# A change to a kernel

A Trainium2 kernel in Tile. Each change is traced through the code before it is run; then its result is given, and at the end why.

## The inputs

From the reference program:

~~~python
D_MODEL = 1024
BATCH = 1
SEQ = 256
DEPTH = 1
N_MIXERS = 3
GRID_W = 64
DEEPNORM_ALPHA = (2 * DEPTH) ** 0.25
DEEPNORM_BETA = (8 * DEPTH) ** -0.25
LN_EPS = 1e-5
GLA_HEADS = 4
GLA_KEY_DIM = D_MODEL // 2
GLA_VAL_DIM = D_MODEL
GLA_HEAD_K = GLA_KEY_DIM // GLA_HEADS
GLA_HEAD_V = GLA_VAL_DIM // GLA_HEADS
GLA_GATE_RANK = 16
GLA_TAU = 16.0
GLA_CHUNK = 64
GLA_NORM_EPS = 1e-6
GLA_IN_WIDTH = 2 * GLA_KEY_DIM + 2 * GLA_VAL_DIM + 2 * GLA_GATE_RANK
HYENA_ORDER = 2
HYENA_POS_EMB = 33
HYENA_FILTER_HIDDEN = 64
HYENA_DECAY_TARGET = 1e-2
HYENA_FAST_DECAY = 0.3
HYENA_SLOW_DECAY = 1.5
HYENA_WINDOW_SHIFT = 0.05
HYENA_FILTER_INIT = 0.05
NA_HEAD_DIM = 32
NA_HEADS = D_MODEL // NA_HEAD_DIM
NA_WIN_ROWS = 8
NA_WIN_COLS = 16
NA_QUERY_COLS = 16
NA_BAND_COLS = NA_WIN_COLS + NA_QUERY_COLS
N_EXPERTS = 32
TOP_K = 4
MOE_D_FF = D_MODEL
SWIGLU_ALPHA = 1.702
SWIGLU_LIMIT = 7.0
N_GLA_LAYERS = len(range(0, DEPTH, N_MIXERS))
N_NA_LAYERS = len(range(2, DEPTH, N_MIXERS))
~~~

The reference program's inputs, by name, type and shape:

~~~text
x: float32 [1, 256, 1024]
ln1_g: float32 [1, 1024]
ln1_b: float32 [1, 1024]
ln2_g: float32 [1, 1024]
ln2_b: float32 [1, 1024]
gla_w_in: float32 [1, 1024, 3104]
gla_gate_w2: float32 [1, 2, 16, 512]
gla_gate_b: float32 [1, 2, 512]
gla_norm_g: float32 [1, 256]
gla_w_out: float32 [1, 1024, 1024]
hy_w_in: float32 [0, 1024, 3072]
hy_b_in: float32 [0, 3072]
hy_conv_w: float32 [0, 3, 3072]
hy_conv_b: float32 [0, 3072]
hy_ffn_w1: float32 [0, 33, 64]
hy_ffn_b1: float32 [0, 64]
hy_sin_freq: float32 [0, 2, 64]
hy_ffn_w2: float32 [0, 64, 64]
hy_ffn_b2: float32 [0, 64]
hy_ffn_w3: float32 [0, 64, 4096]
hy_filt_bias: float32 [0, 2, 1024]
hy_w_out: float32 [0, 1024, 1024]
hy_b_out: float32 [0, 1024]
na_w_in: float32 [0, 1024, 3072]
na_b_in: float32 [0, 3072]
na_rpb: float32 [0, 32, 15, 31]
na_w_out: float32 [0, 1024, 1024]
na_b_out: float32 [0, 1024]
moe_router_w: float32 [1, 1024, 32]
moe_router_b: float32 [1, 32]
moe_w_gu: float32 [1, 32, 1024, 2048]
moe_b_gu: float32 [1, 32, 2048]
moe_w_down: float32 [1, 32, 1024, 1024]
moe_b_down: float32 [1, 32, 1024]
~~~

## The kernel

This version passes the check below.

~~~python
import concourse.bass as bass
import concourse.tile as tile
from concourse import mybir
from concourse._compat import with_exitstack
F32 = mybir.dt.float32
BF = mybir.dt.bfloat16
F32R = mybir.dt.float32r
I32 = mybir.dt.int32
U32 = mybir.dt.uint32
U8 = mybir.dt.uint8
AF = mybir.ActivationFunctionType
OP = mybir.AluOpType
AX = mybir.AxisListType
L, D, P = 256, 1024, 128
H, DK, DV = 4, 128, 256
NE, TOPK, CAP = 32, 4, 64
WIN = 3104
ALPHA = 2.0 ** 0.25
NSLOT = 23
NCH = 12
@with_exitstack
def encoder_kernel(ctx, tc, x, ln1_g, ln1_b, ln2_g, ln2_b, w_in, gate_w2, gate_b, norm_g, w_out,
                   router_w, router_b, w_gu, b_gu, w_down, b_down, out):
    nc = tc.nc
    dve, act, pe, pool, sync = nc.vector, nc.scalar, nc.tensor, nc.gpsimd, nc.sync
    ring = ctx.enter_context(tc.tile_pool(name="ring", bufs=1))
    fixed = ctx.enter_context(tc.tile_pool(name="fixed", bufs=1))
    work = ctx.enter_context(tc.tile_pool(name="work", bufs=2))
    psum = ctx.enter_context(tc.tile_pool(name="psum", bufs=1, space=bass.MemoryType.PSUM))
    dpool = ctx.enter_context(tc.tile_pool(name="dpool", bufs=1, space=bass.MemoryType.DRAM))
    ctx.enter_context(tc.manual_schedule())
    def slot(i, name, shape=(P, 2048), dt=F32):
        return ring.tile(list(shape), dt, name=name, tag=f"s{i}")
    def keep(shape, name, dt=F32, tag=None):
        return fixed.tile(list(shape), dt, name=name, **({"tag": tag} if tag else {}))
    def bank(i, name, shape=(P, 512), dt=F32):
        return psum.tile(list(shape), dt, name=name, tag=f"b{i}")
    def dram(t, off, ap):
        return bass.AP(tensor=t.tensor, offset=t.offset + off, ap=ap)
    def mm(o, l, r, start, stop):
        pe.matmul(o, l, r, start=start, stop=stop, skip_group_check=True)
    def mm3(o, lh, ll, rh, rl, start, stop):
        mm(o, lh, rh, start, False)
        mm(o, lh, rl, False, False)
        mm(o, ll, rh, False, stop)
    def cleave(src, hi, lo, eng):
        act.activation(hi, src, AF.Copy)
        eng.tensor_sub(lo, src, hi.bitcast(F32))
    def cleave_w(src, sh, sl, name, eng):
        hi, lo = (slot(i, name + p, (P, 2, 1024), F32R) for i, p in ((sh, "h"), (sl, "l")))
        cleave(src, hi, lo, eng)
        return hi, lo
    def copy(i, o, a):
        if i:
            act.activation(o, a, AF.Copy)
        else:
            dve.tensor_copy(o, a)
    order = [3, 18, 20, 6, 11, 7, 9, 4, 19, 13, 14, 21, 22, 2, 15, 5, 17, 12, 8, 16, 10, 1, 0]
    chunks = {}
    nload = [0]
    def weight(s, name, e, c, last=False):
        if last and c >= 8:
            t = slot(s, name, (P, 4, 512))
            h, j = divmod(c - 8, 2)
            n = 1 + (c == 11)
            for i in range(n):
                m = 4 // n
                sync.dma_start(t[:, i * m:(i + 1) * m, :],
                               dram(w_down, e * D * D + (j * 4 + i * m) * P * D + h * 512,
                                    [[D, P], [P * D, m], [1, 512]]))
            return t
        if c < 8:
            t = slot(s, name, (P, 2 * D))
            src = dram(w_gu, 0, [[2 * D, P], [1, 2 * D]])
            o = c * P * 2 * D
            big = D * 2 * D
        else:
            t = slot(s, name, (P, 2, D))
            src = dram(w_down, 0, [[D, P], [P * D, 2], [1, D]])
            o = (c - 8) * 2 * P * D
            big = D * D
        src = bass.AP(tensor=src.tensor, offset=src.offset + o + e * big, ap=[list(a) for a in src.ap])
        sync.dma_start(t, src)
        return t
    def next_slot():
        order.append(order.pop(0))
        return order[-1]
    late = {}
    def load_next():
        i = nload[0]
        if i == NCH * (NE - 5) and "ln2" not in late:
            if "rows" in late:
                late["ln2"] = slot(order.pop(0), "ln2", (P, 2, D))
                return
            late["rows"] = rows = slot(order.pop(0), "rows", (2, D))
            act.dma_start(rows[0:1], dram(ln2_g, 0, [[D, 1], [1, D]]))
            act.dma_start(rows[1:2], dram(ln2_b, 0, [[D, 1], [1, D]]))
        elif i < NCH * NE:
            chunks[i] = weight(next_slot(), f"w{i}", i // NCH, i % NCH, i // NCH == NE - 1)
            nload[0] += 1
    xs = slot(0, "xs", (P, 2, D))
    for t in range(2):
        for c in range(2):
            sync.dma_start(xs[:, t, c * 512:(c + 1) * 512], dram(x, t * P * D + c * 512, [[D, P], [1, 512]]))
    mis = slot(1, "mis")
    wgl = mis[:, 0:256].rearrange("p (k c) -> p k c", k=8)
    rw = mis[:, 256:512].rearrange("p (k c) -> p k c", k=8)
    ngb = mis[:, 768:1024]
    glow = mis[:33, 1024:1280]
    rbb = mis[:, 1536:1568]
    sum10 = mis[:, 1632:1696]
    lnT = keep((P, 16), "lnT")
    lnr = mis[:16, 1712:1840]
    sync.dma_start(wgl, dram(w_in, 3072, [[WIN, P], [P * WIN, 8], [1, 32]]))
    wgf = keep((P, 256), "wgf")
    wg = wgf.rearrange("p (k c) -> p k c", k=8)
    gT = wgf[:NE, :]
    c10 = keep((P, 2 * NE), "c10")
    sg = keep((P, 3, D), "sg", tag="xp")
    w2p = sg[:33, 2, :].rearrange("p (d c) -> p d c", d=2)
    pool.memset(w2p, 0.0)
    pool.memset(glow[32:33], 1.0)
    for d in range(2):
        act.dma_start(w2p[d * 16:(d + 1) * 16, d, :], dram(gate_w2, d * 16 * 512, [[512, 16], [1, 512]]))
    act.dma_start(w2p[32:33], dram(gate_b, 0, [[1024, 1], [512, 2], [1, 512]]))
    def load_in(ss, col, name):
        ts = []
        for c in range(4):
            t = slot(ss[c], f"{name}{c}", (P, 2, 1024))
            sync.dma_start(t, dram(w_in, 2 * c * P * WIN + col, [[WIN, P], [P * WIN, 2], [1, 1024]]))
            ts.append(t)
        return ts
    wqk = load_in((2, 3, 4, 5), 0, "wqk")
    sync.dma_start(ngb, dram(norm_g, 0, [[0, P], [1, DV]]))
    sync.dma_start(rw, dram(router_w, 0, [[NE, P], [P * NE, 8], [1, NE]]))
    sync.dma_start(rbb, dram(router_b, 0, [[0, P], [1, NE]]))
    sync.dma_start(lnr[0:8], dram(ln1_g, 0, [[P, 8], [1, P]]))
    sync.dma_start(lnr[8:16], dram(ln1_b, 0, [[P, 8], [1, P]]))
    wv = load_in((6, 7, 8, 9), 1024, "wv")
    ints = slot(19, "ints", (P, 10, P), I32)
    ji, jp, xor = (ints[:, i, :] for i in range(3))
    pool.iota(ji, pattern=[[1, P]], base=0, channel_multiplier=0)
    pool.iota(jp, pattern=[[0, P]], base=0, channel_multiplier=1)
    ident = keep((P, P), "ident")
    dve.tensor_tensor(ident, ji, jp, op=OP.is_equal)
    dve.tensor_tensor(xor, ji, jp, op=OP.bitwise_xor)
    alphai = work.tile([P, P], F32, name="alphai", tag="w")
    dve.tensor_scalar(alphai, ident, ALPHA, None, op0=OP.mult)
    tri = keep((P, P), "tri", BF)
    dve.tensor_tensor(tri, jp, ji, op=OP.is_lt)
    masks = keep((P, 7, P), "masks", U8, tag="wT")
    for i in range(7):
        mk = ints[:, 3 + i, :]
        dve.tensor_scalar(mk, xor, 1 << i, None, op0=OP.bitwise_and)
        pool.tensor_copy(masks[:, i, :], mk)
    ones = keep((P, P), "ones", BF)
    pool.memset(ones, 1.0)
    onesf = keep((P, P), "onesf")
    pool.memset(onesf, 1.0)
    iota32 = keep((P, NE), "iota32", U32)
    pool.iota(iota32, pattern=[[1, NE]], base=0, channel_multiplier=0)
    slots2 = keep((P, 2, CAP), "slots2")
    pool.iota(slots2, pattern=[[0, 2], [1, CAP]], base=1, channel_multiplier=0,
              allow_small_or_imprecise_dtypes=True)
    sel = keep((96, NE), "sel", BF)
    for r in range(3):
        dve.tensor_copy(sel[r * 32:(r + 1) * 32, :], ident[r * 32:(r + 1) * 32, r * 32:(r + 1) * 32])
    eps = keep((P, 2), "eps")
    pool.memset(eps[:, 0:1], 1e-6)
    pool.memset(eps[:, 1:2], 1e-5)
    dummy = keep((P, 1), "dummy")
    def preload(f):
        act.activation(dummy, eps[:, 0:1], f)
    wgs = slot(21, "wgs", (P, 2, 8, 32), F32R)
    wgs = (wgs[:, 0], wgs[:, 1])
    xT = (slot(10, "xTh", (P, 8, L), F32R), slot(22, "xTl", (P, 8, L), F32R))
    n = 0
    for t in range(2):
        for kk in range(2):
            pb = bank(n % 4, "pxT")
            for k in range(4):
                pe.transpose(pb[:, k * P:(k + 1) * P], xs[:, t, (kk * 4 + k) * P:(kk * 4 + k + 1) * P], ident)
            hi, lo = (v[:, kk * 4:kk * 4 + 4, t * P:(t + 1) * P] for v in xT)
            cleave(pb.rearrange("p (k t) -> p k t", k=4), hi, lo, dve)
            n += 1
            if n == 1:
                cleave(wgl, wgs[0], wgs[1], pool)
    pg = bank(4, "pglow")
    for k in range(8):
        mm3(pg[:32, :L], wgs[0][:, k, :], wgs[1][:, k, :], xT[0][:, k, :], xT[1][:, k, :], k == 0, k == 7)
    dve.tensor_copy(glow[:32], pg[:32, :L])
    wqk[0] = cleave_w(wqk[0], 16, 19, "wqk0", pool)
    A = slot(11, "A", (P, 2, H, L))
    na = slot(12, "na", (P, 4, 512))
    av = A.rearrange("p d (a h) t -> p (d a) (h t)", a=2)
    def gate_logits():
        for i in range(4):
            d, hh = divmod(i, 2)
            pb = bank(i, "plog")
            for h in range(2):
                hd = hh * 2 + h
                mm(pb[:, h * L:(h + 1) * L], w2p[:, d, hd * DK:(hd + 1) * DK], glow, True, True)
            dve.tensor_scalar(av[:, i, :], pb, 0.0, None, op0=OP.min)
            dve.scalar_tensor_tensor(na[:, i, :], av[:, i, :], 2.0, pb, op0=OP.mult, op1=OP.subtract)
        wqk[1] = cleave_w(wqk[1], 17, 2, "wqk1", dve)
        for i in range(4):
            act.activation(na[:, i, :], na[:, i, :], AF.Exp)
            if i == 1:
                wqk[2] = cleave_w(wqk[2], 18, 3, "wqk2", pool)
        wqk[3] = cleave_w(wqk[3], 20, 4, "wqk3", dve)
        for i in range(4):
            act.activation(na[:, i, :], na[:, i, :], AF.Ln, bias=1.0)
            dve.tensor_sub(av[:, i, :], av[:, i, :], na[:, i, :])
        for i in range(4):
            act.activation(av[:, i, :], av[:, i, :], AF.Exp, scale=1.0 / 16.0)
    QT = slot(13, "QT", (P, 2, H, L))
    KT = slot(14, "KT", (P, 2, H, L))
    KQ = slot(15, "KQ", (P, 2, H, L))
    scale = DK ** -0.5
    gate_logits()
    pqk = [bank(4 + h, "pqk") for h in range(H)]
    for c in range(4):
        hi, lo = wqk[c]
        for h in range(H):
            for j in range(2):
                cs = slice(j * 512 + h * DK, j * 512 + (h + 1) * DK)
                for kk in range(2):
                    k = 2 * c + kk
                    mm3(pqk[h][:, j * L:(j + 1) * L], hi[:, kk, cs], lo[:, kk, cs], xT[0][:, k, :], xT[1][:, k, :],
                        j == 0 and k == 0, k == 7)
        if c == 1:
            pt = bank(0, "plnT")
            pe.transpose(pt[:, :16], lnr, ident[:16, :16])
            dve.tensor_copy(lnT, pt[:, :16])
            dve.tensor_mul(wg, rw, lnT[:, 0:8][:, :, None].to_broadcast([P, 8, NE]))
            dve.tensor_reduce(sum10[:, :NE], wg.rearrange("p k e -> p e k"), axis=AX.X, op=OP.add)
            dve.tensor_mul(rw, rw, lnT[:, 8:16][:, :, None].to_broadcast([P, 8, NE]))
            dve.tensor_reduce(sum10[:, NE:], rw.rearrange("p k e -> p e k"), axis=AX.X, op=OP.add)
        if c == 2:
            pt = bank(1, "pc10")
            mm(pt[:, :64], onesf, sum10, True, True)
            dve.tensor_copy(c10, pt[:, :64])
            dve.tensor_add(c10[:, NE:], c10[:, NE:], rbb)
    steps = []
    def step(eng):
        i = len(steps)
        t = slot((16, 5, 17)[i % 3], f"step{i}", (P, 2, 1024), F32R)
        cleave((wv + wog)[i // 2][:, i % 2, :], t[:, 0], t[:, 1], eng)
        steps.append(t)
    wog = []
    step(dve)
    step(dve)
    for h in range(H):
        pb = pqk[h]
        act.activation(KQ[:, 1, h, :], pb[:, :L], AF.Copy, scale=scale)
        act.activation(KQ[:, 0, h, :], pb[:, L:], AF.Copy)
        dve.tensor_copy(KT[:, 0, h, :], pb[:, L:])
        pool.tensor_copy(KT[:, 1, h, :], KQ[:, 0, h, :])
        for j, d in ((0, 1), (1, 0)):
            dve.tensor_mul(QT[:, j, h, :], KQ[:, 1, h, :], A[:, d, h, :])
    step(dve)
    wog = load_in((19, 21, 2, 12), 2048, "wog")
    bg = slot(4, "bg", (96, 2 * D))
    bp = keep((96, 2 * D), "bp", BF)
    for r in range(3):
        sync.dma_start(bg[r * 32:(r + 1) * 32, :], dram(b_gu, 0, [[2 * D, NE], [1, 2 * D]]))
    for _ in range(4):
        load_next()
    bias_rows = [slice(64, 96), slice(32, 64), slice(64, 96)]
    def bias_sub(i):
        q = bias_rows[i]
        pool.tensor_sub(bg[q], bg[q], bp[q])
    def bias_copy(i):
        q = bias_rows[i]
        act.activation(bp[q], bg[q], AF.Copy)
    vob = (0, 1, 6, 7)
    pvo = {}
    def proj(i):
        k = i % 8
        hi, lo = steps[i][:, 0], steps[i][:, 1]
        for b in range(4):
            t, nn = divmod(b, 2)
            cs = slice(nn * 512, (nn + 1) * 512)
            ts = slice(t * P, (t + 1) * P)
            if k == 0:
                pvo[b] = bank(vob[b], "pvo")
            pb = pvo[b]
            mm3(pb, xT[0][:, k, ts], xT[1][:, k, ts], hi[:, cs], lo[:, cs], k == 0, k == 7)
            if i == 7:
                act.activation(vv[0][:, t, cs], pb, AF.Copy)
            elif i == 15:
                sgs = sg[:, t, cs]
                act.activation(sgs, pb, AF.Sigmoid)
                dve.tensor_mul(sgs, sgs, pb)
                pool.tensor_mul(sgs.rearrange("p (h v) -> p h v", h=2),
                                sgs.rearrange("p (h v) -> p h v", h=2),
                                ngb[:, None, :].to_broadcast([P, 2, DV]))
    AT = [keep((P, H, 2, P), f"AT{i}", tag=f"sw{i}") for i in range(2)]
    TT = [A, sg[:, 2, :].rearrange("p (d h m) -> p d h m", d=2, h=H)]
    tts = keep((P, D), "tts", tag="ya")
    off = 0
    for lev in range(2, 8):
        w = 2 * H * (L >> lev)
        TT.append(tts[:, off:off + w].rearrange("p (d h m) -> p d h m", d=2, h=H))
        off += w
    def qview(h, half, b):
        base = QT[:, 0, h, half * P:(half + 1) * P]
        ap = [list(base.ap[0]), [2 * b, P // (2 * b)], [H * L + b, 2]]
        if b > 1:
            ap.append([1, b])
        return bass.AP(tensor=base.tensor, offset=base.offset, ap=ap)
    scb = {}
    def score_level(lev):
        for hh in range(2):
            pb = bank(2 + (2 * (lev + 1) + hh) % 4, "psc")
            scb[lev, hh] = pb
            for h in range(2):
                hd = hh * 2 + h
                for half in range(2):
                    o = pb[:, (h * 2 + half) * P:(h * 2 + half + 1) * P]
                    kk = KQ[:, 0, hd, half * P:(half + 1) * P]
                    mm(o, kk, KQ[:, 1, hd, half * P:(half + 1) * P] if lev < 0 else qview(hd, half, 1 << lev),
                       True, True)
    def score_store(lev):
        for hh in range(2):
            dst = AT[0][:, hh * 2:hh * 2 + 2].rearrange("p h a t -> p (h a) t")
            src = scb[lev, hh].rearrange("p (a t) -> p a t", a=4)
            if lev < 0:
                dve.tensor_copy(dst, src)
            else:
                dve.copy_predicated(dst, masks[:, lev:lev + 1, :].to_broadcast([P, 4, P]), src)
    def advance(lev):
        b = 1 << lev
        tv = TT[lev].rearrange("p d h (m s) -> p d (h m) s", s=2)
        g = H * L // (2 * b)
        def decay(T, j, s, d):
            v = T[:, j].rearrange("p h (m s r) -> p (h m) s r", s=2, r=b)[:, :, s, :]
            dve.tensor_mul(v, v, tv[:, d, :, 1 - s:2 - s].to_broadcast([P, g, b]))
        for j in range(2):
            decay(KT, j, j, j)
        if lev < 6:
            for j in range(2):
                kv, kc = (T.rearrange("p h (m s r) -> p (h m) s r", s=2, r=2 * b)[:, :, j, :]
                          for T in (KT[:, j], KQ[:, 0]))
                act.activation(kc, kv, AF.Copy)
        decay(QT, 1, 1, 0)
        decay(QT, 0, 0, 1)
        t2 = TT[lev + 1].rearrange("p d h m -> p d (h m)")
        dve.tensor_mul(t2, tv[:, :, :, 0], tv[:, :, :, 1])
        score_store(lev)
    wo = []
    def load_wo(s):
        c = len(wo)
        t = slot(s, f"wo{c}", (P, 4, 512))
        sync.dma_start(t, dram(w_out, (c % 2) * 4 * P * D + (c // 2) * 512, [[D, P], [P * D, 4], [1, 512]]))
        wo.append(t)
    wos = []
    def step_wo(s, eng):
        i = len(wos)
        t = slot(s, f"wos{i}", (P, 2, 2, 512), F32R)
        cleave(wo[i // 2][:, i % 2 * 2:i % 2 * 2 + 2, :], t[:, 0], t[:, 1], eng)
        wos.append(t)
    vv = []
    score_level(-1)
    score_store(-1)
    for lev in range(7):
        score_level(lev)
        advance(lev)
        if lev == 0:
            load_next()
        proj(2 * lev)
        step(dve)
        if lev == 1:
            bias_copy(0)
            bias_sub(2)
        proj(2 * lev + 1)
        if lev < 6:
            step(dve)
        if lev == 0:
            act.activation(bp, bg, AF.Copy)
            bias_sub(0)
            bias_sub(1)
        elif lev < 3:
            bias_copy(lev)
        if lev == 1:
            vv.append(slot(8, "vv", (P, 2, D)))
        elif lev == 4:
            load_wo(21)
        elif lev == 5:
            load_wo(2)
        elif lev < 6:
            load_next()
            if lev == 2:
                load_next()
    step_wo(5, pool)
    load_wo(15)
    for jt in range(2):
        pb = bank(2 + jt, "poff")
        for h in range(H):
            js, is_ = slice(jt * P, (jt + 1) * P), slice((1 - jt) * P, (2 - jt) * P)
            mm(pb[:, h * P:(h + 1) * P], KT[:, jt, h, js], QT[:, 1 - jt, h, is_], True, True)
        copy(jt, AT[1][:, :, jt, :], pb.rearrange("p (h t) -> p h t", h=H))
    load_next()
    load_next()
    preload(AF.Sigmoid)
    proj(14)
    load_wo(12)
    step_wo(17, pool)
    proj(15)
    preload(AF.Sqrt)
    ss = work.tile([P, 2, H], F32, name="ss", bufs=1)
    rstd = work.tile([P, 2, H], F32, name="rstd", bufs=1)
    o2 = sg
    junk = keep((P, DV), "junk", tag="ya")
    o2T = [slot(i, f"o2T{i}", (P, 2, 4, L), F32R) for i in (8, 1)]
    po = {}
    def values(t, hh):
        pb = bank(4 - t * 2 + hh, "po")
        hs = slice(hh * 2, hh * 2 + 2)
        for h in range(2):
            hd = hh * 2 + h
            for jt in range(2):
                lhs = AT[0][:, hd, t, :] if jt == t else AT[1][:, hd, jt, :]
                mm(pb[:, h * DV:(h + 1) * DV], lhs, vv[0][:, jt, hd * DV:(hd + 1) * DV], jt == 0, jt == 1)
        for h in range(2):
            hd = hh * 2 + h
            act.activation(junk, pb[:, h * DV:(h + 1) * DV], AF.Square, accum_out=ss[:, t, hd:hd + 1])
        act.activation(rstd[:, t, hs], ss[:, t, hs], AF.Sqrt, scale=1.0 / DV, bias=eps[:, 0:1])
        dve.reciprocal(rstd[:, t, hs], rstd[:, t, hs])
        for h in range(2):
            hd = hh * 2 + h
            cs = slice(hd * DV, (hd + 1) * DV)
            dve.scalar_tensor_tensor(o2[:, t, cs], pb[:, h * DV:(h + 1) * DV], rstd[:, t, hd:hd + 1], sg[:, t, cs],
                                     op0=OP.mult, op1=OP.mult)
    def turn_o(t, kk):
        pb = bank(6 + kk, "poT")
        for k in range(4):
            kb = kk * 4 + k
            pe.transpose(pb[:, k * P:(k + 1) * P], o2[:, t, kb * P:(kb + 1) * P], ident)
        hi, lo = (o2T[kk][:, i, :, t * P:(t + 1) * P] for i in range(2))
        cleave(pb.rearrange("p (k t) -> p k t", k=4), hi, lo, dve)
    values(0, 0)
    step_wo(16, dve)
    values(0, 1)
    values(1, 0)
    turn_o(0, 0)
    turn_o(0, 1)
    step_wo(10, dve)
    values(1, 1)
    zT = keep((P, 8, P), "zT", tag="sw0")
    ln1 = (keep((P, D), "ln1g", tag="sw1"), keep((P, D), "ln1b", tag="ya"))
    act.dma_start(ln1[0], dram(ln1_g, 0, [[0, P], [1, D]]))
    act.dma_start(ln1[1], dram(ln1_b, 0, [[0, P], [1, D]]))
    ph = {}
    def out_proj(t, nn, k0=0, k1=8):
        if k0 == 0:
            ph[t, nn] = bank(((0, 1), (2, 3))[t][nn], "ph")
        for k in range(k0, k1):
            w = wos[nn * 4 + k // 2][:, :, k % 2, :]
            o = o2T[k // 4][:, :, k % 4, t * P:(t + 1) * P]
            mm3(ph[t, nn], o[:, 0], o[:, 1], w[:, 0], w[:, 1], k == 0, k == 7)
    xp = keep((P, 2, 3, D), "xp", BF, tag="xp")
    lnst = work.tile([P, 2, 2, 6], F32, name="lnst", bufs=1)
    mv = work.tile([P, 2, 2], F32, name="mv", bufs=1)
    rs = work.tile([P, 2], F32, name="rs", bufs=1)
    sd = work.tile([P, 2], F32, name="sd", bufs=1)
    posp = keep((P, 2, NE), "posp")
    gate = keep((P, 2, NE), "gate")
    mask = keep((P, 2, NE), "mask", BF)
    eqs = keep((P, 2, TOPK, NE), "eqs", tag="wT")
    dfs = work.tile([P, 2, TOPK], F32, name="dfs", bufs=1)
    exs = work.tile([P, 2, TOPK], F32, name="exs", bufs=1)
    sm = work.tile([P, 2], F32, name="sm", bufs=1)
    lg = work.tile([P, 2, NE], F32, name="lg", bufs=1)
    pl = []
    def residual(t, nn, n=1):
        w = 512 // n
        for i in range(n):
            cs = slice(nn * 512 + i * w, nn * 512 + (i + 1) * w)
            dve.scalar_tensor_tensor(xs[:, t, cs], xs[:, t, cs], ALPHA, ph[t, nn][:, i * w:(i + 1) * w],
                                     op0=OP.mult, op1=OP.add)
        dve.bn_stats(lnst[:, t, nn, :], xs[:, t, nn * 512:(nn + 1) * 512])
    def turn_z(t, nn, n=1):
        pb = bank(6 + nn, "pzT")
        for i in range(n):
            ks = range(i * 4 // n, (i + 1) * 4 // n)
            for k in ks:
                kb = nn * 4 + k
                pe.transpose(pb[:, k * P:(k + 1) * P], xs[:, t, kb * P:(kb + 1) * P], ident)
            act.activation(zT[:, nn * 4 + ks[0]:nn * 4 + ks[-1] + 1, :],
                           pb[:, ks[0] * P:(ks[-1] + 1) * P].rearrange("p (k t) -> p k t", k=len(ks)), AF.Copy)
    def stats(t):
        dve.bn_aggr(mv[:, t, :], lnst[:, t])
        act.activation(sd[:, t:t + 1], mv[:, t, 1:2], AF.Sqrt, bias=eps[:, 1:2])
        dve.tensor_scalar(lg[:, t, :], c10[:, :NE], mv[:, t, 0:1], None, op0=OP.mult)
    def inverse(t):
        dve.reciprocal(rs[:, t:t + 1], sd[:, t:t + 1])
        dve.scalar_tensor_tensor(lg[:, t, :], c10[:, NE:], sd[:, t:t + 1], lg[:, t, :], op0=OP.mult, op1=OP.subtract)
    def router(t, k0, k1):
        if not pl:
            pl.append(bank(0, "plg"))
        if t and len(pl) == 1:
            pl.append(bank(2, "plg"))
        for k in range(k0, k1):
            mm(pl[t][:, :NE], zT[:, k, :], wg[:, k, :], k == 0, k == 7)
    def normed(t, nn, nb=None):
        cs = slice(nn * 512, (nn + 1) * 512)
        if nb is None:
            dve.tensor_scalar(xs[:, t, cs], xs[:, t, cs], mv[:, t, 0:1], rs[:, t:t + 1], op0=OP.subtract, op1=OP.mult)
        else:
            act.activation(xs[:, t, cs], xs[:, t, cs], AF.Identity, scale=rs[:, t:t + 1], bias=nb)
    def first_part(t, nn):
        cs = slice(nn * 512, (nn + 1) * 512)
        act.activation(xp[:, t, 0, cs], xs[:, t, cs], AF.Copy)
    rests = [keep((P, D), "rest", tag="bdn"), zT.rearrange("p k t -> p (k t)")]
    def part(t, nn, i, eng=pool):
        cs = slice(nn * 512, (nn + 1) * 512)
        rest = rests[t][:, cs]
        if i == 0:
            eng.tensor_sub(rest, xs[:, t, cs], xp[:, t, 0, cs])
        elif i == 1:
            act.activation(xp[:, t, 1, cs], rest, AF.Copy)
        else:
            eng.tensor_sub(xp[:, t, 2, cs], rest, xp[:, t, 1, cs])
    mx = work.tile([P, 2, 8], F32, name="mx", bufs=1)
    mi = work.tile([P, 2, 8], U32, name="mi", bufs=1)
    oh0 = work.tile([P, 2, CAP], BF, name="oh")
    pp = []
    def top(t):
        dve.tensor_add(lg[:, t, :], lg[:, t, :], pl[t][:, :NE])
        dve.max(mx[:, t, :], lg[:, t, :])
        dve.max_index(mi[:, t, :], mx[:, t, :], lg[:, t, :])
        dve.tensor_tensor(eqs[:, t], iota32[:, None, :].to_broadcast([P, TOPK, NE]),
                          mi[:, t, :TOPK, None].to_broadcast([P, TOPK, NE]), op=OP.is_equal)
        with nc.allow_low_precision(reason="0 or 1"):
            dve.tensor_reduce(mask[:, t, :], eqs[:, t].rearrange("p k e -> p e k"), axis=AX.X, op=OP.add)
        if t == 0:
            pp.append(bank(1, "ppos"))
            mm(pp[0][:, :NE], tri, mask[:, 0, :], True, True)
            mm(pp[0][:, NE:2 * NE], ones, mask[:, 0, :], False, False)
        else:
            mm(pp[0][:, NE:2 * NE], tri, mask[:, 1, :], False, True)
    def places():
        dve.scalar_tensor_tensor(posp.rearrange("p t e -> p (t e)"), pp[0][:, :2 * NE], 1.0,
                                 mask.rearrange("p t e -> p (t e)"), op0=OP.add, op1=OP.mult)
        dve.tensor_tensor(oh0, slots2, posp[:, :, 0:1].to_broadcast([P, 2, CAP]), op=OP.is_equal)
    px0 = []
    def gather0(i):
        if not px0:
            px0.extend(bank(6 + kk, "pxg") for kk in range(2))
        for kk in range(2):
            for t in range(2):
                for k in range(4):
                    mm(px0[kk][:, k * CAP:(k + 1) * CAP], xp[:, t, i, (kk * 4 + k) * P:(kk * 4 + k + 1) * P],
                       oh0[:, t, :], t == 0 and i == 0 and k == 0, t == 1 and i == 2)
    def gates():
        dve.tensor_sub(dfs, mx[:, :, :TOPK], mx[:, :, 0:1].to_broadcast([P, 2, TOPK]))
        for t in range(2):
            act.activation(exs[:, t], dfs[:, t], AF.Exp, scale=rs[:, t:t + 1], accum_out=sm[:, t:t + 1])
        dve.reciprocal(sm, sm)
        dve.tensor_mul(exs, exs, sm[:, :, None].to_broadcast([P, 2, TOPK]))
        for t in range(2):
            dve.tensor_mul(eqs[:, t], eqs[:, t], exs[:, t, :, None].to_broadcast([P, TOPK, NE]))
        dve.tensor_reduce(gate, eqs.rearrange("p t k e -> p t e k"), axis=AX.X, op=OP.add)
    def bias_mm(pgl, e):
        for c in range(4):
            mm(pgl[c // 2][(c % 2) * 64:(c % 2) * 64 + 64, :], sel[:, e:e + 1].to_broadcast([96, CAP]),
               bp[:, c * 512:(c + 1) * 512], True, False)
    acc = {}
    def start_acc(t, nn):
        acc[t * 2 + nn] = bank(t * 2 + nn, "acc")
        mm(acc[t * 2 + nn], alphai, rests[0][:, nn * 512:(nn + 1) * 512], True, False)
    def affine(t, nn):
        cs = slice(nn * 512, (nn + 1) * 512)
        r = rests[0][:, cs]
        dve.tensor_add(r, xp[:, t, 0, cs], xp[:, t, 1, cs])
        dve.tensor_add(r, r, xp[:, t, 2, cs])
        dve.tensor_mul(r, r, ln1[0][:, cs])
        dve.tensor_add(r, r, ln1[1][:, cs])
    out_proj(0, 0, 0, 4)
    turn_o(1, 0)
    turn_o(1, 1)
    out_proj(0, 0, 4, 6)
    out_proj(1, 0, 0, 2)
    step_wo(5, pool)
    out_proj(1, 0, 2, 4)
    step_wo(17, dve)
    out_proj(1, 0, 4, 6)
    step_wo(16, dve)
    out_proj(0, 0, 6, 8)
    residual(0, 0)
    out_proj(1, 0, 6, 8)
    residual(1, 0)
    step_wo(10, pool)
    out_proj(0, 1, 0, 2)
    turn_z(0, 0)
    out_proj(1, 1, 0, 2)
    router(0, 0, 4)
    out_proj(0, 1, 2, 4)
    turn_z(1, 0)
    out_proj(1, 1, 2, 4)
    router(1, 0, 4)
    out_proj(0, 1, 4, 8)
    residual(0, 1)
    stats(0)
    out_proj(1, 1, 4, 6)
    turn_z(0, 1)
    inverse(0)
    normed(0, 0)
    first_part(0, 0)
    part(0, 0, 0)
    normed(0, 1)
    first_part(0, 1)
    part(0, 1, 0)
    out_proj(1, 1, 6, 8)
    residual(1, 1, 2)
    router(0, 4, 8)
    turn_z(1, 1, 2)
    stats(1)
    pgu0 = [bank(4 + i, f"pgu{i}") for i in range(2)]
    bias_mm(pgu0, 0)
    router(1, 4, 8)
    part(0, 0, 1)
    part(0, 0, 2)
    part(0, 1, 1)
    top(0)
    inverse(1)
    nb1 = work.tile([P, 1], F32, name="nb1", bufs=1)
    dve.scalar_tensor_tensor(nb1, mv[:, 1, 0:1], -1.0, rs[:, 1:2], op0=OP.mult, op1=OP.mult)
    normed(1, 0)
    normed(1, 1, nb1)
    first_part(1, 0)
    first_part(1, 1)
    part(1, 0, 0)
    top(1)
    places()
    part(1, 1, 0, dve)
    part(0, 1, 2)
    part(1, 0, 1)
    part(1, 1, 1)
    part(1, 0, 2, dve)
    part(1, 1, 2, dve)
    for i in range(3):
        gather0(i)
    sx = keep((P, 2, 512), "sx", tag="sw0")
    xgf = sx[:, 0, :]
    xg = xgf.rearrange("p (k s) -> p k s", k=8)
    tmp = {}
    def open_tiles():
        tmp["g"] = keep((P, 2, 512), "gl", tag="sw1")
        tmp["ya"] = keep((P, 2, 512), "ya", tag="ya")
        tmp["bdn"] = keep((NE, D), "bdn", tag="bdn")
        act.dma_start(tmp["bdn"], dram(b_down, 0, [[D, NE], [1, D]]))
    wT = keep((P, L), "wT", tag="wT")
    turn = [0]
    def misc(name):
        turn[0] ^= 1
        return bank(6 + turn[0], name)
    def scaled(pbs, xg):
        for h in range(2):
            o, i = xg[:, h * 4:h * 4 + 4, :], pbs[h].rearrange("p (k s) -> p k s", k=4)
            g, b = (lnT[:, j * 8 + h * 4:j * 8 + h * 4 + 4][:, :, None].to_broadcast([P, 4, CAP]) for j in range(2))
            dve.tensor_mul(o, i, g)
            dve.tensor_add(o, o, b)
    def gather(pcol, xg):
        oh = work.tile([P, 2, CAP], BF, name="oh")
        for t in range(2):
            dve.tensor_scalar(oh[:, t, :], slots2[:, 0, :], pcol(t), None, op0=OP.is_equal)
        pb = misc("pxg")
        for k in range(8):
            for i in range(6):
                mm(pb[:, k * CAP:(k + 1) * CAP], xp[:, i // 3, i % 3, k * P:(k + 1) * P], oh[:, i // 3, :],
                   i == 0, i == 5)
        return lambda: scaled((pb[:, :4 * CAP], pb[:, 4 * CAP:]), xg)
    def combine_w(pcol, gcol):
        pb = misc("pW")
        for t in range(2):
            w = work.tile([P, 2, CAP], F32, name="w", tag="w")
            dve.tensor_scalar(w, slots2, pcol(t), gcol(t), op0=OP.is_equal, op1=OP.mult)
            pe.transpose(pb[:, t * P:(t + 1) * P], w.rearrange("p a s -> p (a s)"), ident)
        return lambda: act.activation(wT, pb[:, :L], AF.Copy)
    def first_product(chunk, xg, pgl, bias, after=None, between=None):
        if not pgl:
            pgl = [bank(4 + i, f"pgu{i}") for i in range(2)]
            bias(pgl)
        for k in range(8):
            w = chunk(k)
            for c in range(4):
                mm(pgl[c // 2][(c % 2) * 64:(c % 2) * 64 + 64, :], xg[:, k, :], w[:, c * 512:(c + 1) * 512],
                   False, k == 7)
            if after:
                after()
            if between:
                between(k)
        return pgl
    def swiglu(pgl, fill, post=()):
        g, l, s, aT = tmp["g"][:, 0, :], tmp["g"][:, 1, :], sx[:, 1, :], tmp["ya"][:, 1, :]
        dve.tensor_scalar(g, pgl[0], 7.0, None, op0=OP.min)
        act.activation(s, g, AF.Sigmoid, scale=1.702)
        dve.tensor_scalar(l, pgl[1], 7.0, -7.0, op0=OP.min, op1=OP.max)
        dve.scalar_tensor_tensor(l, l, 1.0, g, op0=OP.add, op1=OP.mult)
        for f in fill:
            f()
        pb = misc("paT")
        for c in range(4):
            if c % 2 == 0:
                cs = slice(c * P, (c + 2) * P)
                dve.tensor_mul(s[:, cs], l[:, cs], s[:, cs])
            pe.transpose(pb[:, c * P:(c + 1) * P], s[:, c * P:(c + 1) * P], ident)
        act.activation(aT, pb, AF.Copy)
        for f in post:
            f()
    def second_product(chunk, after=None):
        y, aT = tmp["ya"][:, 0, :], tmp["ya"][:, 1, :]
        py = misc("py")
        for c in range(4):
            w = chunk(8 + c)
            for j in range(2):
                kk = 2 * c + j
                a0 = (kk % 4) * P + (kk // 4) * CAP
                for h in range(2):
                    mm(py[h * 64:(h + 1) * 64, :], aT[:, a0:a0 + CAP], w[:, j, h * 512:(h + 1) * 512],
                       kk == 0, kk == 7)
            if after:
                after()
        act.activation(y, py, AF.Copy)
    def last_expert(pgl, chunk, after):
        g, l, s, aT = tmp["g"][:, 0, :], tmp["g"][:, 1, :], sx[:, 1, :], tmp["ya"][:, 1, :]
        ys = (tmp["ya"][:, 0, :], xgf)
        pb = misc("paT")
        py = {}
        def turn(i):
            h = slice(i * 256, (i + 1) * 256)
            dve.tensor_scalar(g[:, h], pgl[0][:, h], 7.0, None, op0=OP.min)
            act.activation(s[:, h], g[:, h], AF.Sigmoid, scale=1.702)
            dve.tensor_scalar(l[:, h], pgl[1][:, h], 7.0, -7.0, op0=OP.min, op1=OP.max)
            dve.scalar_tensor_tensor(l[:, h], l[:, h], 1.0, g[:, h], op0=OP.add, op1=OP.mult)
            dve.tensor_mul(s[:, h], l[:, h], s[:, h])
            for c in (2 * i, 2 * i + 1):
                pe.transpose(pb[:, c * P:(c + 1) * P], s[:, c * P:(c + 1) * P], ident)
            act.activation(aT[:, h], pb[:, h], AF.Copy)
        def quarter(h, c, i):
            w = chunk(8 + 2 * h + c)
            for j in (2 * i, 2 * i + 1):
                a0 = j * P + c * CAP
                mm(py[h][(j % 2) * 64:(j % 2) * 64 + 64, :], aT[:, a0:a0 + CAP], w[:, j, :],
                   c == 0 and i == 0, c == 1 and i == 1)
        def spill(h):
            for t in range(2):
                mm(acc[t * 2 + h], wT[:, t * P:(t + 1) * P], ys[h], False, True)
            after(h)
        turn(0)
        py[0] = misc("py")
        quarter(0, 0, 0)
        turn(1)
        preload(AF.Sqrt)
        quarter(0, 1, 0)
        quarter(0, 0, 1)
        quarter(0, 1, 1)
        act.activation(ys[0], py[0], AF.Copy)
        py[1] = misc("py")
        quarter(1, 0, 0)
        quarter(1, 0, 1)
        spill(0)
        quarter(1, 1, 0)
        quarter(1, 1, 1)
        act.activation(ys[1], py[1], AF.Copy)
        spill(1)
    def scatter(last=False):
        y = tmp["ya"][:, 0, :]
        for t in range(2):
            for h in range(2):
                mm(acc[t * 2 + h], wT[h * 64:(h + 1) * 64, t * P:(t + 1) * P], y[h * 64:(h + 1) * 64, :], False, last)
    def pcol(e):
        return lambda t: posp[:, t, e:e + 1]
    def gcol(e):
        return lambda t: gate[:, t, e:e + 1]
    while nload[0] < NSLOT:
        load_next()
    scaled([pb[:, :4 * CAP] for pb in px0], xg)
    cnt = keep((1, 8), "cnt", I32)
    def overflow():
        hold = order[:4]
        many = nc.values_load(cnt[0:1, 0:1], min_val=0, max_val=L)
        with tc.If(many > CAP):
            cols = dpool.tile([2, 2, P, NE], F32, name="cols")
            for j, src in ((0, posp), (1, gate)):
                for t in range(2):
                    sync.dma_start(cols[j, t], src[:, t, :])
            with tc.For_i(0, NE, 1) as e:
                pg = work.tile([P, 2, 2], F32, name="pg", bufs=1)
                row = slot(hold[2], "row", (1, 2 * D))
                with nc.allow_non_contiguous_dma(reason="a column"):
                    for j in range(2):
                        for t in range(2):
                            base = cols[j, t]
                            sync.dma_start(pg[:, j, t:t + 1],
                                           bass.AP(tensor=base.tensor, offset=base.offset + e, ap=[[NE, P], [1, 1]]))
                sync.dma_start(row, bass.AP(tensor=b_gu.tensor, offset=b_gu.offset + e * (2 * D),
                                            ap=[[2 * D, 1], [1, 2 * D]]))
                for r in range(1, L // CAP):
                    dve.tensor_scalar(pg[:, 0, :], pg[:, 0, :], float(CAP), None, op0=OP.subtract)
                    p_, g_ = (lambda t: pg[:, 0, t:t + 1]), (lambda t: pg[:, 1, t:t + 1])
                    xo = slot(hold[3], "xo", (P, 8, CAP))
                    gather(p_, xo)()
                    combine_w(p_, g_)()
                    def chunk(c):
                        return weight(hold[c % 2], f"o{r}_{c}", e, c)
                    def bias_row(pgl):
                        for c in range(4):
                            mm(pgl[c // 2][(c % 2) * 64:(c % 2) * 64 + 64, :], onesf[0:1, :CAP],
                               row[:, c * 512:(c + 1) * 512], True, False)
                    pgl = first_product(chunk, xo, None, bias_row)
                    swiglu(pgl, [])
                    second_product(chunk)
                    scatter()
    e_over = NE - 2
    pending = False
    for e in range(NE):
        fill, post = [], []
        end = e == NE - 1
        def early(k):
            if k == 4:
                combine_w(pcol(e), gcol(e))()
        def first(k):
            if 2 <= k < 6:
                start_acc(*divmod(k - 2, 2))
            if k < 4:
                affine(*divmod(k, 2))
            elif k == 4:
                gates()
                preload(AF.Sigmoid)
        pgl = first_product(lambda c: chunks[NCH * e + c], xg, None if e else pgu0, lambda pgl: bias_mm(pgl, e), load_next,
                            early if end else first if e == 0 else None)
        if end:
            break
        if pending:
            scatter()
        if e == 0:
            open_tiles()
        if e == 1:
            for t in range(2):
                pt = misc("pgT")
                pe.transpose(pt[:NE, :P], gate[:, t, :], ident)
                act.activation(gT[:, t * P:(t + 1) * P], pt[:NE, :P], AF.Copy)
            pc = misc("pcnt")
            for t in range(2):
                mm(pc[:1, :NE], ones[:, :1], mask[:, t, :], t == 0, t == 1)
            cmax = keep((1, 8), "cmax")
            dve.max(cmax, pc[:1, :NE])
            dve.tensor_copy(cnt, cmax)
        if e == 2:
            for t in range(2):
                for nn in range(2):
                    mm(acc[t * 2 + nn], gT[:, t * P:(t + 1) * P], tmp["bdn"][:, nn * 512:(nn + 1) * 512], False, False)
        fill.append(combine_w(pcol(e), gcol(e)))
        post.append(gather(pcol(e + 1), xg))
        swiglu(pgl, fill, post)
        second_product(lambda c: chunks[NCH * e + c], load_next)
        if e == e_over:
            scatter()
            overflow()
        pending = e != e_over
        if e == NE - 3:
            rows, ln2 = late["rows"], late["ln2"]
            for j in range(2):
                for c in range(2):
                    pb = misc("pln2")
                    mm(pb, ident[0:2, j:j + 1].to_broadcast([2, P]), rows[:, c * 512:(c + 1) * 512], True, True)
                    act.activation(ln2[:, j, c * 512:(c + 1) * 512], pb, AF.Copy)
    st2 = work.tile([P, 2, 2, 6], F32, name="st2", bufs=1)
    mv2 = work.tile([P, 2, 2], F32, name="mv2", bufs=1)
    rs2 = work.tile([P, 2], F32, name="rs2", bufs=1)
    nb2 = work.tile([P, 1], F32, name="nb2", bufs=1)
    z = slot(next_slot(), "z", (P, 2, D))
    halves = [slice(0, 512), slice(512, 1024)]
    def stats2(h):
        for t in range(2):
            dve.bn_stats(st2[:, t, h, :], acc[t * 2 + h])
            if h:
                dve.bn_aggr(mv2[:, t, :], st2[:, t])
                act.activation(rs2[:, t:t + 1], mv2[:, t, 1:2], AF.Sqrt, bias=eps[:, 1:2])
    def store(t, a, b):
        sync.dma_start(dram(out, t * P * D + a, [[D, P], [1, b - a]]), z[:, t, a:b])
    def spread(t, h):
        dve.scalar_tensor_tensor(z[:, t, halves[h]], acc[t * 2 + h], mv2[:, t, 0:1], ln2[:, 0, halves[h]],
                                 op0=OP.subtract, op1=OP.mult)
    def shift(t, h):
        dve.scalar_tensor_tensor(z[:, t, halves[h]], z[:, t, halves[h]], rs2[:, t:t + 1], ln2[:, 1, halves[h]],
                                 op0=OP.mult, op1=OP.add)
    last_expert(pgl, lambda c: chunks[NCH * (NE - 1) + c], stats2)
    dve.reciprocal(rs2, rs2)
    dve.scalar_tensor_tensor(nb2, mv2[:, 1, 0:1], -1.0, rs2[:, 1:2], op0=OP.mult, op1=OP.mult)
    zh = z[:, 1, halves[1]]
    act.activation(zh, acc[3], AF.Identity, scale=rs2[:, 1:2], bias=nb2)
    pool.tensor_mul(zh, zh, ln2[:, 0, halves[1]])
    pool.tensor_add(zh, zh, ln2[:, 1, halves[1]])
    for t, h in ((0, 0), (0, 1), (1, 0)):
        spread(t, h)
        shift(t, h)
        store(t, h * 512, h * 512 + 512)
    store(1, 512, D)
_INS = ['x', 'ln1_g', 'ln1_b', 'ln2_g', 'ln2_b', 'gla_w_in', 'gla_gate_w2', 'gla_gate_b', 'gla_norm_g',
        'gla_w_out', 'moe_router_w', 'moe_router_b', 'moe_w_gu', 'moe_b_gu', 'moe_w_down', 'moe_b_down']
_OUT = (1, L, D)
def kernel(**inputs):
    import numpy as _np
    import concourse.bacc as _bacc
    from concourse.bass_utils import run_bass_kernel_spmd as _run
    nc = _bacc.Bacc("TRN2", target_bir_lowering=False, num_devices=1, dynamic_dma_scratch_size=64)
    arrays, args = {}, []
    for name in _INS:
        a = _np.ascontiguousarray(inputs[name])
        arrays[f"in_{name}_dram"] = a
        args.append(nc.dram_tensor(f"in_{name}_dram", a.shape, mybir.dt.from_np(a.dtype), kind="ExternalInput").ap())
    args.append(nc.dram_tensor("out_0_dram", _OUT, F32, kind="ExternalOutput").ap())
    with tile.TileContext(nc) as tc:
        encoder_kernel(tc, *args)
    r = _run(nc, [arrays], core_ids=[0])
    return r.results[0]["out_0_dram"]
~~~

## The check

Each version is built for the chip and then run in the instruction-level simulator with its race detector on. The run must end, and the outputs must be finite and agree with the reference within bounds. A version can fail by a data race, a semaphore race, a deadlock, NaN or inf, wrong values, a read of memory that it has not written, or a refusal by the build. The simulator fills memory that was never written with NaN and refuses most reads of bytes that still belong to an earlier tile. Tile gives a tile its slot at its first write; tiles of one tag take their slots in the order in which the code first writes them, while other ready work may be reordered; a deadlock over slots is found when the kernel is built. The race detector takes semaphore waits and drains, with what follows from them, as order. Queue order serves between TensorE's matmuls and transposes, except in the row-tile case below; on another engine it does not order a compute instruction's write after an earlier compute instruction's read, whatever the distance. It also counts as data races, when nothing orders them, two engines on one PSUM bank and 32-partition quadrant, reads included; two matmuls from different row tiles of one tiling mode into one bank and quadrant; and two Pool instructions in which different Q7 cores both read or both write the same 16 partitions, the cores being counted from each operand's start partition. A wait on an engine's compute instruction covers its earlier compute instructions. Most reads of SBUF or PSUM bytes last written under another tensor's name are refused, padding included.

## Change 1, to the kernel above

~~~diff
--- before.py
+++ after.py
@@ -651,7 +651,7 @@
         tmp["ya"] = keep((P, 2, 512), "ya", tag="ya")
         tmp["bdn"] = keep((NE, D), "bdn", tag="bdn")
         act.dma_start(tmp["bdn"], dram(b_down, 0, [[D, NE], [1, D]]))
-    wT = keep((P, L), "wT", tag="wT")
+    wTs = [keep((P, L), "wT", tag="wT"), wgf]
     turn = [0]
     def misc(name):
         turn[0] ^= 1
@@ -672,7 +672,7 @@
                 mm(pb[:, k * CAP:(k + 1) * CAP], xp[:, i // 3, i % 3, k * P:(k + 1) * P], oh[:, i // 3, :],
                    i == 0, i == 5)
         return lambda: scaled((pb[:, :4 * CAP], pb[:, 4 * CAP:]), xg)
-    def combine_w(pcol, gcol):
+    def combine_w(pcol, gcol, wT):
         pb = misc("pW")
         for t in range(2):
             w = work.tile([P, 2, CAP], F32, name="w", tag="w")
@@ -693,14 +693,12 @@
             if between:
                 between(k)
         return pgl
-    def swiglu(pgl, fill, post=()):
-        g, l, s, aT = tmp["g"][:, 0, :], tmp["g"][:, 1, :], sx[:, 1, :], tmp["ya"][:, 1, :]
+    def swiglu(pgl, aT, post=()):
+        g, l, s = tmp["g"][:, 0, :], tmp["g"][:, 1, :], sx[:, 1, :]
         dve.tensor_scalar(g, pgl[0], 7.0, None, op0=OP.min)
         act.activation(s, g, AF.Sigmoid, scale=1.702)
         dve.tensor_scalar(l, pgl[1], 7.0, -7.0, op0=OP.min, op1=OP.max)
         dve.scalar_tensor_tensor(l, l, 1.0, g, op0=OP.add, op1=OP.mult)
-        for f in fill:
-            f()
         pb = misc("paT")
         for c in range(4):
             if c % 2 == 0:
@@ -710,8 +708,7 @@
         act.activation(aT, pb, AF.Copy)
         for f in post:
             f()
-    def second_product(chunk, after=None):
-        y, aT = tmp["ya"][:, 0, :], tmp["ya"][:, 1, :]
+    def second_product(chunk, y, aT, after=None):
         py = misc("py")
         for c in range(4):
             w = chunk(8 + c)
@@ -747,7 +744,7 @@
                    c == 0 and i == 0, c == 1 and i == 1)
         def spill(h):
             for t in range(2):
-                mm(acc[t * 2 + h], wT[:, t * P:(t + 1) * P], ys[h], False, True)
+                mm(acc[t * 2 + h], wTs[(NE - 1) % 2][:, t * P:(t + 1) * P], ys[h], False, True)
             after(h)
         turn(0)
         py[0] = misc("py")
@@ -766,11 +763,10 @@
         quarter(1, 1, 1)
         act.activation(ys[1], py[1], AF.Copy)
         spill(1)
-    def scatter(last=False):
-        y = tmp["ya"][:, 0, :]
-        for t in range(2):
+    def scatter(wT, y, ts=(0, 1)):
+        for t in ts:
             for h in range(2):
-                mm(acc[t * 2 + h], wT[h * 64:(h + 1) * 64, t * P:(t + 1) * P], y[h * 64:(h + 1) * 64, :], False, last)
+                mm(acc[t * 2 + h], wT[h * 64:(h + 1) * 64, t * P:(t + 1) * P], y[h * 64:(h + 1) * 64, :], False, False)
     def pcol(e):
         return lambda t: posp[:, t, e:e + 1]
     def gcol(e):
@@ -801,9 +797,11 @@
                 for r in range(1, L // CAP):
                     dve.tensor_scalar(pg[:, 0, :], pg[:, 0, :], float(CAP), None, op0=OP.subtract)
                     p_, g_ = (lambda t: pg[:, 0, t:t + 1]), (lambda t: pg[:, 1, t:t + 1])
-                    xo = slot(hold[3], "xo", (P, 8, CAP))
+                    own = slot(hold[3], "own")
+                    xo = own[:, 0:512].rearrange("p (k s) -> p k s", k=8)
+                    yo, ao, wo_ = own[:, 512:1024], own[:, 1024:1536], own[:, 1536:1792]
                     gather(p_, xo)()
-                    combine_w(p_, g_)()
+                    combine_w(p_, g_, wo_)()
                     def chunk(c):
                         return weight(hold[c % 2], f"o{r}_{c}", e, c)
                     def bias_row(pgl):
@@ -811,17 +809,18 @@
                             mm(pgl[c // 2][(c % 2) * 64:(c % 2) * 64 + 64, :], onesf[0:1, :CAP],
                                row[:, c * 512:(c + 1) * 512], True, False)
                     pgl = first_product(chunk, xo, None, bias_row)
-                    swiglu(pgl, [])
-                    second_product(chunk)
-                    scatter()
+                    swiglu(pgl, ao)
+                    second_product(chunk, yo, ao)
+                    scatter(wo_, yo)
     e_over = NE - 2
-    pending = False
     for e in range(NE):
-        fill, post = [], []
+        post = []
         end = e == NE - 1
         def early(k):
+            if k == 3:
+                scatter(wTs[(e - 1) % 2], tmp["ya"][:, 0, :])
             if k == 4:
-                combine_w(pcol(e), gcol(e))()
+                combine_w(pcol(e), gcol(e), wTs[e % 2])()
         def first(k):
             if 2 <= k < 6:
                 start_acc(*divmod(k - 2, 2))
@@ -834,33 +833,34 @@
                             early if end else first if e == 0 else None)
         if end:
             break
-        if pending:
-            scatter()
         if e == 0:
             open_tiles()
+        if e == 0:
+            pt = misc("pgT")
+            for t in range(2):
+                pe.transpose(pt[:NE, t * P:(t + 1) * P], gate[:, t, :], ident)
+            act.activation(gT, pt[:NE, :L], AF.Copy)
         if e == 1:
             for t in range(2):
-                pt = misc("pgT")
-                pe.transpose(pt[:NE, :P], gate[:, t, :], ident)
-                act.activation(gT[:, t * P:(t + 1) * P], pt[:NE, :P], AF.Copy)
+                for nn in range(2):
+                    mm(acc[t * 2 + nn], gT[:, t * P:(t + 1) * P], tmp["bdn"][:, nn * 512:(nn + 1) * 512], False, False)
+        if e == 3:
             pc = misc("pcnt")
             for t in range(2):
                 mm(pc[:1, :NE], ones[:, :1], mask[:, t, :], t == 0, t == 1)
             cmax = keep((1, 8), "cmax")
             dve.max(cmax, pc[:1, :NE])
             dve.tensor_copy(cnt, cmax)
-        if e == 2:
-            for t in range(2):
-                for nn in range(2):
-                    mm(acc[t * 2 + nn], gT[:, t * P:(t + 1) * P], tmp["bdn"][:, nn * 512:(nn + 1) * 512], False, False)
-        fill.append(combine_w(pcol(e), gcol(e)))
-        post.append(gather(pcol(e + 1), xg))
-        swiglu(pgl, fill, post)
-        second_product(lambda c: chunks[NCH * e + c], load_next)
+        combine_w(pcol(e), gcol(e), wTs[e % 2])()
+        take_x = gather(pcol(e + 1), xg)
+        if e:
+            scatter(wTs[(e - 1) % 2], tmp["ya"][:, 0, :], (0,))
+            post.append(lambda: scatter(wTs[(e - 1) % 2], tmp["ya"][:, 0, :], (1,)))
+        post.append(take_x)
+        swiglu(pgl, tmp["ya"][:, 1, :], post)
+        second_product(lambda c: chunks[NCH * e + c], tmp["ya"][:, 0, :], tmp["ya"][:, 1, :], load_next)
         if e == e_over:
-            scatter()
             overflow()
-        pending = e != e_over
         if e == NE - 3:
             rows, ln2 = late["rows"], late["ln2"]
             for j in range(2):
~~~

### Trace

1. The diff's hunks, in order.
 - `wTs = [keep(... "wT"), wgf]`: the combine weights alternate between tag "wT" and the tile `wgf` ([128,256] F32).
 - `combine_w`, `swiglu`, `second_product` and `scatter` take `wT`, `aT` and `y` as arguments. `fill` goes, and `scatter` gains `ts` and always passes stop False.
 - `spill` reads `wTs[(NE - 1) % 2]`, which is `wgf`.
 - `overflow`: one ring tile `own` [128,2048] in `hold[3]` holds xo, yo, ao and wo_.
 - `early` scatters at k 3 and combines at k 4.
 - `pending` goes. The gate transpose moves to e 0 in one bank, the bdn matmuls move to e 1, and the count moves to e 3.
 - The loop tail copies the weights at once, and scatters expert e-1 in two parts during expert e. The scatter before `overflow()` goes.

2. Does `wgf` still hold something live when it becomes a weight buffer? Its users are `wg` (read by `router`, finished before expert 0), then `gT = wgf[:NE, :]`.
 - e 0: `act.activation(gT, pt[:NE, :L], AF.Copy)` writes rows 0-31, and the weights go to `wTs[0]`.
 - e 1: the four bdn matmuls read gT first, and only then does `combine_w(..., wTs[1])()` write all 128 rows of `wgf`.
 - No later line reads gT. The write after the PE reads is ACT after PE on one tracked tile, so Tile generates the wait. Closed.

3. Is `wTs[0]` written while tag "wT" is still `eqs`? `gates()` runs at k 4 of expert 0 and is the last user of `eqs`. The first write of wT is the `combine_w` copy after that product, so the release comes earlier in the code. Sizes: masks 896 bytes, eqs 1024, wT 1024. Closed.

4. Weight buffers by hand.
 - e 0: writes wT. Scatter is skipped, since `if e:` is false.
 - e 1: writes wgf; scatter reads `wTs[0]`, which is expert 0.
 - e 2: writes wT, whose readers were both scatter parts of e 1; scatter reads wgf.
 - e 15: writes wgf; scatter reads wT of expert 14.
 - e 30: writes wT; scatter reads wgf of expert 29.
 - e 31: at k 3 scatter reads `wTs[0]`, expert 30. At k 4 wgf is written. `spill` reads wgf, expert 31.
 Every expert is added exactly once.

5. Is `y` overwritten before the deferred scatter? The part for t 0 is issued before `swiglu`, and the part for t 1 inside `post`. Both precede `second_product`, whose `act.activation(y, py, AF.Copy)` is the next write of `ya[:, 0, :]`. The lambda reads `e` late but runs in the same trip. For expert 30 the scatter comes at k 3 of expert 31, and `last_expert` writes `ys[0]` only after that. Closed.

6. Does `overflow` disturb the pending y or wT of expert 30? Its calls now write `wo_`, `ao`, `yo` and `xo`, all in `own`. Columns are 0-512, 512-1024, 1024-1536 and 1536-1792 of 2048, disjoint. It still writes `tmp["g"]` and `sx[:, 1, :]`, which are dead after expert 30's second product. `xg` in `sx[:, 0, :]` keeps expert 31's gather. `ya` and `wTs[0]` are untouched.
 - First writers under the name `own`: `scaled` writes xo, the ACT copy writes wo_, the ACT copy of paT writes ao, and the copy of py writes yo. Each precedes its reads.
 - The slot is the same `hold[3]` with 8 KiB per partition, the size of the ring's tiles. By the end of e 30 the load calls number 23 + 31·12 = 395, two of them spent on rows and ln2, so 393 exceeds 384 and all chunks are issued. The live last twelve sit at the back of the 21-entry `order`, away from its first four. Each r's `own` waits only on the previous r's reads, which come earlier in the code.

7. Banks 6 and 7 under `misc`, as a question of a slot cycle. px0 is read by `scaled` before the loop.
 - e 0: pgT 7, pW 6, pxg 7, paT 6, py 7.
 - e 1: pW 6, pxg 7, paT 6, py 7.
 - e 3: pcnt 6, pW 7, pxg 6, paT 7, py 6.
 In each trip the pW copy is issued before paT's first write, because `combine_w(...)()` runs at once. `take_x` reads pxg in `post`, before py's first write. pgT's ACT read precedes pxg, and pcnt's `dve.max` precedes pxg. No reader stands behind the writer that needs its bank, so no cycle forms.
 In e 31, pW is copied at k 4, before paT and the two py tiles.

8. pgT now takes two fp32 transposes in one bank, columns 0-127 and 128-255, 32 partitions. The second may clear bits, but the Trainium skill on PSUM says only bits are cleared, not data, and nothing accumulates there. ACT reads exactly `[:NE, :L]`, all written. `gate` was written by `gates()` at k 4.

9. Row tiles in the accumulators. `scatter` uses K = 64 at rows 0 for h 0 and rows 64 for h 1, into `acc[t * 2 + h]`: row 0 goes to banks 0 and 2, row 64 to banks 1 and 3. The split by t does not change that pairing, so no bank sees both row tiles of this mode from the scatters. The bdn matmuls are K = 32 at row 0, another mode, and every bank gets that same row tile from them. At k 3 of expert 31 the surrounding product writes banks 4 and 5 with K = 128. No collision in one mode.

10. Accumulation: `start_acc` opens each of banks 0-3 over 512 columns and 128 partitions with start True at k 2 to 5 of e 0. bdn at e 1 and every scatter use start False, so they add where bits are set, as the Trainium skill on PSUM describes. Nothing else starts in these banks. `spill` ends with stop True on all four before `stats2`.

11. bdn: the ACT-queue load is issued in `open_tiles` at e 0, after `start_acc` has read `rests[0]` under the same tag. It is consumed one expert later through a tracked dependency. The only cost of reading sooner is waiting.

12. Count: `cnt` is written at e 3 from `mask` and `ones`, both kept, and read by `values_load` at e 30. `cmax` is [1,8] from `dve.max`, as needed.

13. Cross-engine order in the new tail. DVE writes w, PE transposes, ACT copies to the weight buffer, PE gathers, PE scatters y (its ACT copy issued in the prior trip), then DVE and ACT work of `swiglu`, then paT. Each wait points at earlier code. Tag "w" with two buffers: alphai's last read is at k 5 of e 0, before the second w tile needs its slot.

14. Weighing: the riskiest new access is the full write of `wgf` at e 1 over gT; the bdn matmuls placed above it close it. The pending expert 30 data across `overflow` is the next, closed by `own`. The sums are the same terms in another order. No fault remains, and the version is forecast to pass.

Verdict before the run: it passes the check (chance of passing: 90 in 100).

### Result

The version passed the check.

## Why change 1 passed

A near version deadlocked:

~~~text
DeadlockException: Deadlock detected!
Tile paT_1529 (needed by I-1531, InstMatmult from kernel.py::707) is waiting for a slot of tag 'b7' of pool 'psum' (bufs=1); all of that tag's slots are held by pW_1466.
Tile w31_1547 (needed by I-1548, InstDMACopy from kernel.py::83) is waiting for a slot of tag 's19' of pool 'ring' (bufs=1); all of that tag's slots are held by w8_761.
If the tiles on a line above must be live at the same time, raise bufs= for their tag or give some of them another tag.
  line 916, in kernel: with tile.TileContext(nc) as tc:
~~~

From that version to this one (the hunks that bear on the fault; 2 others are left out):

~~~diff
--- before.py
+++ after.py
@@ -652,5 +652,5 @@
         tmp["bdn"] = keep((NE, D), "bdn", tag="bdn")
         act.dma_start(tmp["bdn"], dram(b_down, 0, [[D, NE], [1, D]]))
-    wT = keep((P, L), "wT", tag="wT")
+    wTs = [keep((P, L), "wT", tag="wT"), wgf]
     turn = [0]
     def misc(name):
@@ -836,9 +836,14 @@
         if e == 0:
             open_tiles()
+        if e == 0:
+            pt = misc("pgT")
+            for t in range(2):
+                pe.transpose(pt[:NE, t * P:(t + 1) * P], gate[:, t, :], ident)
+            act.activation(gT, pt[:NE, :L], AF.Copy)
         if e == 1:
             for t in range(2):
-                pt = misc("pgT")
-                pe.transpose(pt[:NE, :P], gate[:, t, :], ident)
-                act.activation(gT[:, t * P:(t + 1) * P], pt[:NE, :P], AF.Copy)
+                for nn in range(2):
+                    mm(acc[t * 2 + nn], gT[:, t * P:(t + 1) * P], tmp["bdn"][:, nn * 512:(nn + 1) * 512], False, False)
+        if e == 3:
             pc = misc("pcnt")
             for t in range(2):
@@ -847,14 +852,10 @@
             dve.max(cmax, pc[:1, :NE])
             dve.tensor_copy(cnt, cmax)
-        if e == 2:
-            for t in range(2):
-                for nn in range(2):
-                    mm(acc[t * 2 + nn], gT[:, t * P:(t + 1) * P], tmp["bdn"][:, nn * 512:(nn + 1) * 512], False, False)
-        take_w = combine_w(pcol(e), gcol(e), wT)
+        combine_w(pcol(e), gcol(e), wTs[e % 2])()
         take_x = gather(pcol(e + 1), xg)
         if e:
-            scatter(wT, tmp["ya"][:, 0, :], (0,))
-            post.append(lambda: scatter(wT, tmp["ya"][:, 0, :], (1,)))
-        post.extend((take_w, take_x))
+            scatter(wTs[(e - 1) % 2], tmp["ya"][:, 0, :], (0,))
+            post.append(lambda: scatter(wTs[(e - 1) % 2], tmp["ya"][:, 0, :], (1,)))
+        post.append(take_x)
         swiglu(pgl, tmp["ya"][:, 1, :], post)
         second_product(lambda c: chunks[NCH * e + c], tmp["ya"][:, 0, :], tmp["ya"][:, 1, :], load_next)
~~~

The place most likely to break is the pair of `misc` banks: at experts 0 to 30 pW and paT share a bank (at expert 0: pW 6, pxg 7, paT 6). The line that keeps it right is `combine_w(pcol(e), gcol(e), wTs[e % 2])()`: the ACT copy that frees pW is issued before `swiglu` first writes paT.

The near version held that copy as `take_w` and ran it in `post`, behind paT's transposes and paT's own copy. In its expert 0 the toggle starts at 7, so pW took b7, pxg b6, and paT needed b7 again: the message's "paT_1529 ... tag 'b7' ... held by pW_1466". The second line likely follows from the first: w8 in s19 is expert 0's chunk 8, read only in `second_product`, and w31 (23 + 8) is the load due there.

Copying early needs a second buffer, because the deferred t 1 scatter still reads the previous weights. `wTs = [keep((P, L), "wT", tag="wT"), wgf]` supplies it, and the bdn matmuls at expert 1 read gT before `wgf` is rewritten.

The rule, from the message and the code: a one-slot bank's last reader must not be queued behind the write that waits for that bank.

The trace in hindsight. Step 7 decided it: its bank sequence recounts correctly and names the immediate pW copy, which the near deadlock confirms. Step 10 is false at "on all four before `stats2`": `spill(0)` closes banks 0 and 2, `stats2(0)` runs, and only then does `spill(1)` close banks 1 and 3. Step 6 is false at "Each r's `own` waits only on the previous r's reads": the first one follows chunk 366 in `hold[3]`, expert 30's chunk 6, whose reads are also earlier code. Neither alters the finding. The pass settles the doubt over `wgf` for the checker. It settles the doubt over the expert 30 data across `overflow` only if the run entered the `tc.If(many > CAP)` branch, which the result does not show. No chip run is shown.

To carry over. When a change defers or reorders evacuation of alternating one-slot PSUM banks, list each trip's banks and check that every bank's last read is issued before the next tile's first write there. When an early evacuation then needs a second buffer, check the last reads of whatever that buffer held.
